# A change to a kernel

A Trainium2 kernel in Tile. Each change is traced through the code before it is run; then its result is given, and at the end why.

## The inputs

From the reference program:

~~~python
D_MODEL = 1024
BATCH = 1
SEQ = 512
DEPTH = 2
DEC_BATCH = 8
DEC_SEQ = 8
PAST_LEN = 4096
PAGE_SIZE = 128
N_META = 16
N_MIXERS = 2
N_LAYERS_A = (DEPTH + 1) // 2
N_LAYERS_B = DEPTH // 2
S5_WIDTH = D_MODEL
S5_GROUP = 16
S5_GROUPS = S5_WIDTH // S5_GROUP
S5_STATE = 64
RG_WIDTH = D_MODEL
RG_BLOCKS = 4
RG_BLOCK = RG_WIDTH // RG_BLOCKS
RG_CONV = 4
RG_C = 8.0
FF_WIDTH = 2816
FF_CONV = 3
DN_ALPHA = (2 * DEPTH) ** 0.25
DN_BETA = (8 * DEPTH) ** -0.25
LN_EPS = 1e-5
kernel_name = "s5_rglru_convffn_deepnorm_meta_step"
~~~

The reference program's inputs, by name, type and shape:

~~~text
x_prompt: float32 [1, 512, 1024]
x_sample: float32 [8, 8, 1024]
state_s5_re: float32 [1, 8, 64, 64]
state_s5_im: float32 [1, 8, 64, 64]
state_rg_h: float32 [1, 8, 1024]
state_rg_conv: float32 [1, 8, 3, 1024]
state_ffn_conv: float32 [2, 8, 2, 5632]
meta_tokens: float32 [16, 1024]
s5_w_in: float32 [1, 1024, 1024]
s5_lam_re: float32 [1, 64, 64]
s5_lam_im: float32 [1, 64, 64]
s5_log_step: float32 [1, 64]
s5_b_re: float32 [1, 64, 64, 16]
s5_b_im: float32 [1, 64, 64, 16]
s5_c_re: float32 [1, 64, 16, 64]
s5_c_im: float32 [1, 64, 16, 64]
s5_d: float32 [1, 1024]
s5_w_out: float32 [1, 1024, 2048]
rg_w_in: float32 [1, 1024, 2048]
rg_conv_w: float32 [1, 4, 1024]
rg_conv_b: float32 [1, 1024]
rg_w_gates: float32 [1, 4, 256, 512]
rg_b_gates: float32 [1, 2048]
rg_lam: float32 [1, 1024]
rg_w_out: float32 [1, 1024, 1024]
ffn_w_up: float32 [2, 1024, 5632]
ffn_conv_w: float32 [2, 3, 5632]
ffn_conv_b: float32 [2, 5632]
ffn_w_down: float32 [2, 2816, 1024]
ln_g: float32 [2, 2, 1024]
ln_b: float32 [2, 2, 1024]
~~~

## The kernel

This version passes the check below. Parts that the changes do not touch are left out, as marked.

~~~python
import math
from contextlib import ExitStack
import concourse.bass as bass
import concourse.tile as tile
from concourse import mybir
from concourse.masks import make_identity
F32 = mybir.dt.float32
F32R = mybir.dt.float32r
I32 = mybir.dt.int32
AF = mybir.ActivationFunctionType
ALU = mybir.AluOpType
P = 128
NT = 592
TP = 528
HALF = 296
C0 = 216
DM = 8
FT = 22
NP = 32
CH = 8
NK = 74
KP = 66
ALPHA = 4.0 ** 0.25
EPS = 1e-5
MAGIC = 1.5 * 2.0 ** 23
GROUPS = ((0, 8), (8, 15), (15, 22))
AHEAD = (8, 15)
NQ = 4
NG = 2 * NQ
SHARED = (2, 5, 7)
CENTER = 4
PJ0 = 5
S5_COLS = dict(lre=(0, 32), lim=(32, 64), ls=(64, 96), dsk=(96, 104), sre=(104, 360), sim=(360, 616),
               sst=(616, 1128))
S5_N0, S5_N = 104, 1128
SM_COLS = dict(fcw=(0, 264), fcb=(264, 352), rcw=(352, 384), rcb=(384, 392), bg=(392, 408), lam=(408, 416),
               lng=(416, 448), lnb=(448, 480), h0=(480, 544), rhist=(544, 736))
SM_N = 736
def ffn_keys(l):
    keys = []
    up = lambda q: [("up", l, q), ("up", l, q + FT)]
    done = 0
    for g, (k0, k1) in enumerate(GROUPS):
        while done < min(k1 + 1, FT):
            keys += up(done)
            done += 1
        keys += [("down", l, g, m) for m in range(DM)]
    return keys
def rg_keys():
    x = lambda n: [("rgin", DM + 2 * n), ("rgin", DM + 2 * n + 1)] if n < 4 else []
    gate = lambda n: [("rgin", 2 * n), ("rgin", 2 * n + 1)] if n < 4 else []
    keys = x(0) + x(1) + gate(0) + [("rgg", 0)]
    for n in range(1, 4):
        keys += x(n + 1) + [("rgg", n)] + gate(n)
    return keys + [("rgout", m) for m in range(DM)]
def trunk(tc, x, xn, s5p, s5bc, smp, fhist, w5i, w5o, wri, wrg, wro, wup, wdn, o_y, o_s5, o_rgh, o_rgc, o_ffc):
    nc = tc.nc
    V, G, A, T = nc.vector, nc.gpsimd, nc.scalar, nc.tensor
    with ExitStack() as ctx:
        cst = ctx.enter_context(tc.tile_pool(name="cst", bufs=1))
        wp = ctx.enter_context(tc.tile_pool(name="wp", bufs=1))
        hlp = ctx.enter_context(tc.tile_pool(name="hlp", bufs=1))
        rp = ctx.enter_context(tc.tile_pool(name="rp", bufs=1))
        RES = [rp.tile([P, NT], F32, name=f"res{m}") for m in range(DM)]
        pp = ctx.enter_context(tc.tile_pool(name="pp", bufs=1, space=bass.MemoryType.PSUM))
        order = [0, 1, 2, 3]
        def psum(i=None):
            i = order[0] if i is None else i
            order.remove(i)
            order.append(i)
            return pp.tile([P, 1024], F32, tag=f"mm{i}", name="mm")
# ... lines 72 to 92 left out
        at = {"load": 0, "hi": 0, "conv": 0, "get": 0}
        def load(to):
            while at["load"] < min(to, len(keys)):
                src, kk = source(keys[at["load"]])
                t = wp.tile([P, 8, P], F32, tag="wraw", name="wraw", bufs=3)
                nc.sync.dma_start(t[:, 0:kk, :], src)
                raw[at["load"]] = (t, kk)
                at["load"] += 1
        def convert_hi(to):
            while at["hi"] < min(to, len(keys)):
                t, kk = raw[at["hi"]]
                hi = wp.tile([P, 8, P], F32R, tag="whi", name="whi", bufs=4)
                A.activation(hi[:, 0:kk, :], t[:, 0:kk, :], AF.Copy)
                ready[at["hi"]] = [hi, None]
                at["hi"] += 1
        def convert_lo(to, eng=V):
            while at["conv"] < min(to, len(keys)):
                t, kk = raw.pop(at["conv"])
                hi = ready[at["conv"]][0]
                lo = wp.tile([P, 8, P], F32R, tag="wlo", name="wlo", bufs=4)
                eng.tensor_tensor(lo[:, 0:kk, :], t[:, 0:kk, :], hi[:, 0:kk, :].bitcast(F32), op=ALU.subtract)
                ready[at["conv"]][1] = lo
                at["conv"] += 1
        def pump(load_to, conv_to, eng=V):
            load(load_to)
            while at["conv"] < min(conv_to, len(keys)):
                convert_hi(at["conv"] + 1)
                convert_lo(at["conv"] + 1, eng)
        def weights(key, ahead=True, eng=V):
            i = at["get"]
            assert keys[i] == key, (keys[i], key)
            at["get"] += 1
            if ahead:
                pump(i + 5, i + 3, eng)
            return ready.pop(i)
        def mm3(out, w, k, xh, xl, start, stop):
            hi, lo = w
            T.matmul(out, hi[:, k, :], xh, start=start, stop=False)
            T.matmul(out, hi[:, k, :], xl, start=False, stop=False)
            T.matmul(out, lo[:, k, :], xh, start=False, stop=stop)
        def part(ps, w, srcs, cols, k0=0, k1=None, first=True, last=True, wk=0):
            k1 = len(srcs) if k1 is None else k1
            into(ps[:, C0 + cols[0]:C0 + cols[1]], w, srcs, cols, k0, k1, first, last, wk)
        def into(out, w, srcs, cols, k0, k1, first, last, wk=0):
            c0, c1 = cols
            for k in range(k0, k1):
                xh, xl = srcs[k]
                mm3(out, w, wk + k, xh[:, c0:c1], xl[:, c0:c1], first and k == k0, last and k == k1 - 1)
        def split(src, hi, lo, scols=slice(0, NT)):
            A.activation(hi[:, scols], src[:, scols], AF.Copy)
            V.tensor_tensor(lo[:, scols], src[:, scols], hi[:, scols].bitcast(F32), op=ALU.subtract)
        ident = cst.tile([P, P], F32, name="ident")
        make_identity(nc, ident)
        ones = cst.tile([P, P], F32, name="ones")
        V.memset(ones, 1.0 / 1024.0)
        sm = cst.tile([P, SM_N], F32, name="sm")
# ... lines 149 to 156 left out
        def hlpair():
            return (hlp.tile([P, NT], F32R, tag="hl", name="hi", bufs=16),
                    hlp.tile([P, NT], F32R, tag="hl", name="lo", bufs=16))
        def expm1_steps(pool, src, shape, name, both=True):
            def t(tag, dt=F32):
                return pool.tile(shape, dt, tag=f"ex_{tag}_{shape[1]}", name=f"{name}_{tag}")
# ... lines 163 to 181 left out
            ex = pool.tile(shape, F32, name=f"{name}_ex")
# ... lines 183 to 190 left out
            res = pool.tile(shape, F32, name=f"{name}_em1")
# ... lines 192 to 194 left out
        def expm1(*args):
            g = expm1_steps(*args)
            while True:
                try:
                    next(g)
                except StopIteration as end:
                    return end.value
        FULL = ((0, HALF), (HALF, NT))
        HX = [hlpair() for _ in range(DM)]
        GY, GL, GW = [None] * DM, {}, {}
        def glu_part(m, h, k1, ahead=True):
            if m not in GW:
                GW[m] = (weights(("s5out", m), ahead), weights(("s5out", m + DM), ahead))
            ps, k0 = GL.pop((m, h), None) or (psum(), 0)
            c0, c1 = FULL[h]
            for i, w in enumerate(GW[m]):
                for k in range(k0, k1):
                    mm3(ps[:, 512 * i:512 * i + HALF], w, k, GY[k][0][:, c0:c1], GY[k][1][:, c0:c1], k == 0, k == DM - 1)
            GL[m, h] = ps, k1
        with ExitStack() as c5:
            dp = c5.enter_context(tc.tile_pool(name="dp", bufs=1, space=bass.MemoryType.DRAM))
            s5 = c5.enter_context(tc.tile_pool(name="s5", bufs=1))
            sp0 = s5.tile([P, S5_N0], F32, name="sp0")
            nc.sync.dma_start(sp0, s5p[:, 0:S5_N0])
            sp1 = s5.tile([P, 2, NP, 8], F32, name="sp1")
            bB = s5.tile([P, DM, 2, NQ * 16], F32, name="bB")
            col = lambda n: sp0[:, S5_COLS[n][0]:S5_COLS[n][1]]
            lre, lim, ls, dsk = col("lre"), col("lim"), col("ls"), col("dsk")
            sb = s5.tile([P, 2 * CH - 1, 16], F32, name="lagsb")
            G.memset(sb[:, 0:CH - 1, :], 0.0)
            diag = s5.tile([P, 16], F32, name="diag")
# ... lines 226 to 228 left out
            bsts = [s5.tile([P, 2, NQ, 32], F32, name=f"bst{b}") for b in range(2)]
            for t in bsts:
                G.memset(t, 0.0)
            sel_a, sel_b = (s5.tile([P, NQ, 16, CH], F32, name=f"sel{n}") for n in range(2))
# ... lines 233 to 240 left out
            apr, api, nai = (s5.tile([P, NP, CH + 1], F32, name=f"ap{n}") for n in range(3))
            G.memset(apr[:, :, 0:1], 1.0)
            G.memset(api[:, :, 0:1], 0.0)
            def wide():
                return s5.tile([P, 2, HALF], F32, tag="t", name="t", bufs=4)
            stage = [RES[k] if k < 4 else wide().rearrange("p a t -> p (a t)") for k in range(DM)]
            def split_x(k, h):
                c = slice(HALF * h, HALF * h + HALF)
                nc.sync.dma_start(stage[k][:, c], x[k, :, c])
                A.activation(HX[k][0][:, c], stage[k][:, c], AF.Copy)
                V.tensor_tensor(HX[k][1][:, c], stage[k][:, c], HX[k][0][:, c].bitcast(F32), op=ALU.subtract)
            S = [P, NP]
            cnt = [0]
            def small(shape=None, dt=F32):
                cnt[0] += 1
                if shape is not None:
                    return s5.tile(shape, dt, name=f"pv{cnt[0]}")
                n, slots = cnt[0], NT // NP
                v = RES[DM - 1 - n // slots][:, NP * (n % slots):NP * (n % slots) + NP]
                return v if dt == F32 else v.bitcast(dt)
# ... lines 261 to 264 left out
            def tt(a, b, op, out):
                V.tensor_tensor(out, a, b, op=op)
            def parameters():
# ... lines 268 to 305 left out
                def cmul(a, n, o0):
                    shape = [P, NP, n]
                    ar, ai = (v[:, :, a:a + 1].to_broadcast(shape) for v in (apr, api))
                    xr, xi = (v[:, :, 1:1 + n] for v in (apr, api))
                    outr, outi = (v[:, :, o0:o0 + n] for v in (apr, api))
                    t = tc_[:, :, 0:n]
                    yield tt(ai, xi, ALU.mult, t)
                    yield tt(ar, xr, ALU.mult, outr)
                    yield tt(outr, t, ALU.subtract, outr)
                    yield tt(ai, xr, ALU.mult, t)
                    yield tt(ar, xi, ALU.mult, outi)
                    yield tt(outi, t, ALU.add, outi)
# ... lines 318 to 320 left out
                for r_, t in enumerate((apr, api)):
                    A.activation(apw[:, :, r_], t[:, :, 0:CH].rearrange("p (q i) j -> p q i j", i=NQ), AF.Copy)
                ph1, ph2, ph4 = small(None, I32), small(None, I32), small(None, I32)
                yield V.tensor_scalar(ph1, r, 2.0 ** 31 / math.pi, 2147483520.0, op0=ALU.mult, op1=ALU.min)
# ... lines 325 to 337 left out
                yield tt(nr, lim, ALU.mult, t0)
                yield tt(qi, t0, ALU.subtract, qi)
                yield tt(qi, den, ALU.mult, qi)
                yield V.tensor_scalar(nai, api, -1.0, None, op0=ALU.mult)
# ... lines 342 to 344 left out
            bb = s5.tile([P, DM, 2, NQ, 16], F32, name="bb")
            bT = bB.rearrange("p q a c -> p q (a c)")
            aT = s5.tile([P, DM // 2, P], F32, name="aT")
            apw = RES[4][:, 0:512].rearrange("p (q r i j) -> p q r i j", q=DM, r=2, i=NQ)
            def bbar(a0, a1):
                n = a1 - a0
                shape = [P, n, NQ, 16]
                t = wide()
                t1, t2 = (t[:, i, 0:64 * n].rearrange("p (q i h) -> p q i h", q=n, h=16) for i in range(2))
                qv = [v[:, NQ * a0:NQ * a1].rearrange("p (q i) -> p q i", i=NQ)[:, :, :, None].to_broadcast(shape)
                      for v in (qr, qi)]
                br, bi = (bB[:, a0:a1, a].rearrange("p q (i h) -> p q i h", h=16) for a in range(2))
                for (a, b, op), r in zip(((br, bi, ALU.subtract), (bi, br, ALU.add)), range(2)):
                    V.tensor_tensor(t1, a, qv[0], op=ALU.mult)
                    V.tensor_tensor(t2, b, qv[1], op=ALU.mult)
                    V.tensor_tensor(bb[:, a0:a1, r], t1, t2, op=op)
            sm8 = s5.tile([P, 2, NP, 8], F32, name="sm8")
            m8b = m8[:, :, None].to_broadcast([P, NP, 8])
            hold = s5.tile([P, NP, 2, 9], F32, name="hold")
            sxt = [s5.tile([P, 2, NQ, NK + 1], F32, name=f"sx{b}") for b in range(2)]
            for t in sxt:
                G.memset(t[:, :, :, 0:1], 0.0)
            U, XW, CC, BST, VV, BT, TOE = {}, {}, {}, {}, {}, {}, {}
            UT, UD, GD, PJ, PH, D0, ST = {}, {}, {}, {}, {}, {}, {}
            def by_group(dram):
                return dram.rearrange("c t -> (c t)").rearrange("(g p k) -> p g k", g=NG, k=NK)
            def project(m, h):
                if h == 0:
                    UT[m] = (weights(("s5in", m), False), s5.tile([P, NT], F32, tag="ut", name="ut", bufs=2))
                w, ut = UT[m]
                c0, c1 = FULL[h]
                ps = psum(3 if m < PJ0 and h else 0)[:, 0:HALF]
                for k in range(DM):
                    mm3(ps, w, k, HX[k][0][:, c0:c1], HX[k][1][:, c0:c1], k == 0, k == DM - 1)
                PJ[m, h] = ps
            def projected(m, h):
                c0, c1 = FULL[h]
                A.activation(UT[m][1][:, c0:c1], PJ.pop((m, h)), AF.Copy)
                if h == 1:
                    UD[m] = dp.tile([P, NT], F32, name=f"ud{m}")
                    nc.scalar.dma_start(UD[m], UT[m][1])
            def fetch_u(q):
                U[q] = s5.tile([P, NG, NK], F32, tag="u", name="u", bufs=3)
                nc.sync.dma_start(U[q], by_group(UD.pop(q)))
            def phases(a):
                n2 = 2 * NQ
                ph = s5.tile([P, NK, n2], I32, tag="ph", name="ph")
                V.tensor_copy(ph[:, 0, :], ph8[:, n2 * a:n2 * a + n2])
                n = 1
                while n < KP:
                    w = min(n, KP - n)
                    V.tensor_tensor(ph[:, n:n + w, :], ph[:, 0:w, :], ph[:, n - 1:n, :].to_broadcast([P, w, n2]),
                                    op=ALU.add)
                    n += w
                V.tensor_copy(ph[:, KP:NK, :], ph[:, 0:1, :].to_broadcast([P, NK - KP, n2]))
                pc = s5.tile([P, NK, n2], I32, tag="t", name="pc", bufs=4)
                V.tensor_tensor(pc.rearrange("p k q -> p (k q)"), ph.rearrange("p k q -> p (k q)"),
                                quarter.to_broadcast([P, NK * n2]), op=ALU.add)
                PH[a] = ph, pc
            def tables(a):
                for t, c in zip(PH.pop(a), (HALF, 0)):
                    for i in range(2):
                        A.activation(RES[2 * a + i][:, c:c + HALF].rearrange("p (q k) -> p q k", q=NQ),
                                     t[:, :, NQ * i:NQ * i + NQ].rearrange("p k i -> p i k"), AF.Sin,
                                     scale=2 * math.pi / 2.0 ** 32)
            def fetch_c(q):
                CC[q] = s5.tile([P, 256], F32, tag="bc", name="bc", bufs=2)
                nc.sync.dma_start(CC[q], s5bc[q, :, 128:384])
            def assemble(q):
                cc = CC[q].rearrange("p (a i g h) -> p a i g h", a=2, g=2, h=16)
                c = s5.tile([P, 2, NQ, 16], F32, tag="cq", name="cq", bufs=2)
                bst = bsts[q % 2]
                for g in range(2):
                    rows = slice(64 * g, 64 * g + 64)
                    A.activation(c[rows, 0], cc[rows, g, :, g, :], AF.Copy)
                    A.activation(c[rows, 1], cc[rows, 1 - g, :, g, :], AF.Copy, scale=-1.0)
                    for r in range(2):
                        A.activation(bst[rows, r, :, 16 * g:16 * g + 16], bb[rows, q, r], AF.Copy)
                CC[q] = c
            def turn(dst, srcs):
                pt = psum(2)
                for n, s_ in enumerate(srcs):
                    T.transpose(pt[:, n * P:(n + 1) * P], s_, ident)
                n = len(srcs)
                A.activation(dst, pt[:, 0:n * P].rearrange("p (n s) -> p n s", n=n), AF.Copy)
            def turn_b(a0, a1):
                turn(bT[:, a0:a1], [bb[:, q].rearrange("p r i h -> p (r i h)") for q in range(a0, a1)])
            def flip_b(q):
                BT[q] = s5.tile([P, 3, NQ * P], F32, tag="bt", name="bt")
                pt = psum(0).rearrange("p (r c) -> p r c", r=2)
                for i in range(NQ):
                    for r in range(2):
                        rows = slice(64 * r, 64 * r + 64)
                        T.matmul(pt[:, r, i * P:(i + 1) * P], sel_b[rows, i].rearrange("p h j -> p (h j)"),
                                 bT[rows, q, :], start=True, stop=True)
                A.activation(BT[q][:, 0:2], pt, AF.Copy)
                A.activation(BT[q][:, 2], pt[:, 1], AF.Copy, scale=-1.0)
            def spread(q):
                XW[q] = pt = psum(2).rearrange("p (r c) -> p r c", r=2)
                for i in range(NQ):
                    for r in range(2):
                        rows = slice(32 * (q % 2 * 2 + r), 32 * (q % 2 * 2 + r) + 32)
                        T.matmul(pt[:, r, i * P:(i + 1) * P], sel_a[rows, i].rearrange("p h j -> p (h j)"),
                                 aT[rows, q // 2, :], start=True, stop=True)
            def operators(q):
                b3, pt = BT.pop(q), XW[q]
                XW[q] = s5.tile([P, 2, 2, NQ * P], F32, tag="xw", name="xw")
                for r, part in enumerate((b3[:, 0:2], b3[:, 0:3:2])):
                    V.tensor_tensor(XW[q][:, r], part, pt[:, r:r + 1, :].to_broadcast([P, 2, NQ * P]), op=ALU.mult)
            def carries(q):
                c = CC[q]
                VV[q] = v = s5.tile([P, 4, NQ, CH, 16], F32, tag="v", name="v", bufs=2)
                sh = [P, NQ, CH, 16]
                for m, (a, b) in enumerate(((0, apr), (1, api), (0, nai), (1, apr))):
                    G.tensor_tensor(v[:, m], c[:, a, :, None, :].to_broadcast(sh),
                                    b[:, NQ * q:NQ * q + NQ, 1:CH + 1, None].to_broadcast(sh), op=ALU.mult)
            def lags(q):
                v, c, bst = VV[q], CC.pop(q), bsts[q % 2]
                pl = psum(2)
                for n in range(2):
                    for i in range(NQ):
                        T.matmul(pl[32 * i:32 * i + 32, 0:16], bst[:, n, i, :], c[:, n, i, :], start=n == 0, stop=n == 1)
                for n in range(4):
                    for i in range(NQ):
                        T.matmul(pl[32 * i:32 * i + 32, 16:P], bst[:, n // 2, i, :],
                                 v[:, n, i, 0:CH - 1, :].rearrange("p d h -> p (d h)"), start=n == 0, stop=n == 3)
                BST[q] = pl
            def windows(q):
                pl = BST.pop(q)
                A.activation(sb[:, CH:2 * CH - 1, :].rearrange("p d h -> p (d h)"), pl[:, 16:P], AF.Copy)
                V.scalar_tensor_tensor(sb[:, CH - 1, :], diag, dsk[:, q:q + 1], pl[:, 0:16],
                                       op0=ALU.mult, op1=ALU.add)
                TOE[q] = dp.tile([NG, P, P], F32, name=f"td{q}")
                src = bass.AP(tensor=sb.tensor, offset=sb.offset, ap=[sb.ap[0], [16, CH], [1, P]])
                nc.sync.dma_start(TOE[q].rearrange("g (h j) c -> (g h) j c", j=CH), src)
            def fetch_lags(q):
                lagged = s5.tile([P, NG, P], F32, tag="lagged", name="lagged", bufs=2)
                nc.sync.dma_start(lagged, TOE[q].rearrange("g p c -> p g c"))
                TOE[q] = lagged
            def decays(q):
                d0 = s5.tile([P, NQ, NK], F32, tag="d0", name="d0")
                A.activation(d0, m8[:, NQ * q:NQ * q + NQ, None].to_broadcast([P, NQ, NK]), AF.Copy)
                G.memset(d0[:, :, 0:1], 0.0)
                G.memset(d0[:, :, KP:NK], 0.0)
                D0[q] = d0
            def states(q):
                u, x_ = U[q], XW.pop(q)
                pb, pt = [], psum(1)
                for n, terms in enumerate(((x_[:, 0, 0], x_[:, 1, 1]), (x_[:, 1, 0], x_[:, 0, 1]))):
                    ps = pt[:, 512 * n:512 * n + HALF]
                    for i in range(NQ):
                        for t, w in enumerate(terms):
                            for g in range(2):
                                T.matmul(ps[64 * g:64 * g + 64, NK * i:NK * i + NK],
                                         w[:, P * i + 64 * g:P * i + 64 * g + 64], u[:, 2 * i + g, :],
                                         start=t == 0, stop=t == 1)
                    pb.append(ps)
                ST[q] = pb
            both = [P, 2, HALF]
            def scans(q):
                cs_ = RES[q].rearrange("p (a t) -> p a t", a=2)
                a, b = (v[:, None, :].to_broadcast(both) for v in ST.pop(q))
                m1, m2 = wide(), wide()
                V.tensor_tensor(m1, a, cs_, op=ALU.mult)
                V.tensor_tensor(m2, b, cs_, op=ALU.mult)
                V.tensor_tensor(m1[:, 0], m1[:, 0], m2[:, 1], op=ALU.add)
                V.tensor_tensor(m1[:, 1], m2[:, 0], m1[:, 1], op=ALU.subtract)
                v = m1.rearrange("p a (q k) -> p a q k", q=NQ)[:, :, :, KP:NK]
                V.tensor_tensor(v, v, sm8[:, :, NQ * q:NQ * q + NQ, :], op=ALU.add)
                d0 = D0.pop(q).rearrange("p q k -> p (q k)")
                for r in range(2):
                    V.tensor_tensor_scan(m1[:, r], d0, m1[:, r], 0.0, ALU.mult, ALU.add)
                ST[q] = m1, m2
            def turned(q):
                cs_ = RES[q].rearrange("p (a t) -> p a t", a=2)
                m1, m2 = ST.pop(q)
                m3 = wide()
                V.tensor_tensor(m2, m1[:, 0:1].to_broadcast(both), cs_, op=ALU.mult)
                V.tensor_tensor(m3, m1[:, 1:2].to_broadcast(both), cs_, op=ALU.mult)
                sx = sxt[q % 2]
                quad = lambda t: t.rearrange("p (q k) -> p q k", q=NQ)
                V.tensor_tensor(sx[:, 0, :, 1:NK + 1], quad(m2[:, 0]), quad(m3[:, 1]), op=ALU.subtract)
                V.tensor_tensor(sx[:, 1, :, 1:NK + 1], quad(m2[:, 1]), quad(m3[:, 0]), op=ALU.add)
            def ends(q):
                sx, n = sxt[q % 2], slice(NQ * q, NQ * q + NQ)
                A.activation(hold[:, n].rearrange("p n r s -> p r n s"), sx[:, :, :, KP:NK + 1], AF.Copy)
                A.activation(sx[:, :, :, KP:NK], sp1[:, :, n, :], AF.Copy)
            def outputs(q):
                v, toe, u, sx = VV.pop(q), TOE.pop(q), U.pop(q), sxt[q % 2]
                gu = s5.tile([P, NG, NK], F32, tag="gu", name="gu", bufs=2)
                pt = psum(3)
                ps = [pt[:, 512 * g:512 * g + HALF] for g in range(2)]
                at_ = lambda g, i: ps[g][:, NK * i:NK * i + NK]
                for i in range(NQ):
# ... lines 539 to 550 left out
                GD[q] = dp.tile([P, NT], F32, name=f"gd{q}")
                nc.scalar.dma_start(by_group(GD[q]), gu)
            def fetch_gy(q):
                gd = by_group(GD.pop(q)).rearrange("(j h) g k -> g h j k", j=CH)
                for g in range(NG):
                    (nc.sync, nc.scalar)[g % 2].dma_start(RES[q][16 * g:16 * g + 16, :].rearrange("p (j k) -> p j k", j=CH), gd[g])
            def run(f, q, *a):
                if 0 <= q < DM:
                    f(q, *a)
            def residual(m0, m1):
                for m in range(m0, m1):
                    nc.sync.dma_start(RES[m], xn[m])
            def split_gy(q, eng=V):
                GY[q] = hlpair()
                gy = RES[q].rearrange("p (j k) -> p k j", j=CH)
                hi, lo = (t.rearrange("p (k j) -> p k j", j=CH) for t in GY[q])
                A.activation(hi, gy, AF.Copy)
                eng.tensor_tensor(lo, gy, hi.bitcast(F32), op=ALU.subtract)
            ahead = parameters()
            def some(n):
                for _ in range(n):
                    next(ahead, None)
            def convert_next():
                convert_hi(at["conv"] + 1)
                convert_lo(at["conv"] + 1)
            proj = [(m, h) for m in range(PJ0, DM) for h in (0, 1)]
            def project_next():
                if proj:
                    project(*proj[0])
            def projected_next():
                if proj:
                    projected(*proj.pop(0))
            with tc.manual_schedule():
                some(24)
                for k in range(DM):
                    split_x(k, 0)
                    if k == 0:
                        load(1)
                        convert_next()
                    some(2)
                    if k == 3:
                        load(2)
                project(0, 0)
                convert_next()
                for k in range(DM):
                    split_x(k, 1)
                    some(3)
                nc.sync.dma_start(bB, s5bc[:, :, 0:128].rearrange("q p (a c) -> p q a c", a=2))
                nc.sync.dma_start(sp1, s5p[:, S5_COLS["sre"][0]:S5_COLS["sim"][1]].rearrange(
                    "p (r n s) -> p r n s", r=2, s=8))
                load(3)
                fetch_c(0)
                fetch_c(1)
                load(4)
                projected(0, 0)
                project(0, 1)
                convert_next()
                projected(0, 1)
                load(5)
                project(1, 0)
                projected(1, 0)
                some(40)
                project(1, 1)
                convert_next()
                projected(1, 1)
                some(200)
                bbar(0, 2)
                project(2, 0)
                turn(aT, [apw[:, 2 * n:2 * n + 2].rearrange("p q r i j -> p (q r i j)") for n in range(DM // 2)])
                projected(2, 0)
                turn_b(0, 2)
                convert_next()
                load(6)
                project(2, 1)
                projected(2, 1)
                phases(0)
                flip_b(0)
                spread(0)
                operators(0)
                project(3, 0)
                projected(3, 0)
                fetch_u(0)
                fetch_u(1)
                tables(0)
                assemble(0)
                G.tensor_tensor(sm8[:, 0], sp1[:, 0], m8b, op=ALU.mult)
                G.tensor_tensor(sm8[:, 1], sp1[:, 1], m8b, op=ALU.mult)
                carries(0)
                decays(0)
                project(3, 1)
                projected(3, 1)
                nc.sync.dma_start(sm, smp)
                fetch_c(2)
                convert_next()
                bbar(2, 5)
                flip_b(1)
                assemble(1)
                turn_b(2, 5)
                project(4, 0)
                projected(4, 0)
                project(4, 1)
                projected(4, 1)
                for s in range(DM):
                    last = s == DM - 1
                    if s:
                        run(fetch_u, s + 1)
                        run(fetch_c, s + 2)
                    load(min(at["conv"] + 3, 12))
                    states(s)
                    scans(s)
                    if last:
                        lags(s)
                        windows(s)
                    else:
                        project_next()
                        spread(s + 1)
                        operators(s + 1)
                        projected_next()
                    run(ends, s - 1)
                    run(outputs, s - 1)
                    run(fetch_gy, s - 2)
                    turned(s)
                    if not last:
                        run(carries, s + 1)
                        lags(s)
                        windows(s)
                    fetch_lags(s)
                    if at["conv"] < 12:
                        convert_next()
                    if s == 0:
                        phases(1)
                        tables(1)
                        phases(2)
                        tables(2)
                        bbar(5, 8)
                        phases(3)
                        tables(3)
                        turn_b(5, 8)
                    run(flip_b, s + 2)
                    run(assemble, s + 2)
                    run(decays, s + 1)
                    project_next()
                    projected_next()
                    run(split_gy, s - 3)
                    if s == 6:
                        GL[0, 0] = psum(0), 0
                        glu_part(0, 0, 4, False)
                a, b = DM - 2, DM - 1
                if at["conv"] < 12:
                    convert_next()
                glu_part(0, 0, 5, False)
                GL[0, 1] = psum(1), 0
                glu_part(0, 1, 5, False)
                ends(b)
                split_gy(a - 1)
                fetch_gy(a)
                residual(0, 4)
                outputs(b)
                load(15)
                GL[1, 0] = psum(2), 0
                glu_part(1, 0, 6, False)
                glu_part(0, 0, 6, False)
                glu_part(0, 1, 6, False)
                fetch_gy(b)
                split_gy(a)
                GL[1, 1] = psum(3), 0
                glu_part(1, 1, 6, False)
                for m in range(2):
                    for h in range(2):
                        glu_part(m, h, b, False)
                st = s5.tile([P, NP, 2, 9], F32, tag="gu", name="st", bufs=2)
# ... lines 722 to 725 left out
                residual(4, 7)
                split_gy(b)
                residual(7, 8)
        wk = ctx.enter_context(tc.tile_pool(name="wk", bufs=1))
        def tmp():
            return wk.tile([P, NT], F32, tag="tmp", name="tmp", bufs=11)
        def hltiles():
            return [(wk.tile([P, NT], F32R, tag="hb", name="hi", bufs=16),
                     wk.tile([P, NT], F32R, tag="hb", name="lo", bufs=16)) for _ in range(DM)]
        def stat(tag):
            return wk.tile([P, NT], F32, tag=tag, name=tag)
        class Norm:
            def __init__(self, i, scale=1.0):
                self.i, self.eps = i, scale * EPS
                self.s1, self.s2, self.last, self.rest = stat("s1"), stat("s2"), None, i > 0
            def add(self, m, c):
                cs_ = slice(*c)
                z = RES[m][:, cs_]
                if m == 0:
                    A.activation(self.s2[:, cs_], z, AF.Square)
# ... lines 746 to 753 left out
            def mean(self, c):
                self.total(self.pst[:, 0:c[1] - c[0]], self.s1, RES[DM - 1], c)
            def square(self, c):
                self.total(self.pst[:, 512:512 + c[1] - c[0]], self.s2, self.last, c)
            def total(self, out, s, last, c):
                cs_ = slice(*c)
                rest = c[1] == NT and self.rest
                T.matmul(out, ones, s[:, cs_], start=True, stop=not rest)
                if rest:
                    T.matmul(out, ones, last[:, cs_], start=False, stop=True)
# ... lines 764 to 779 left out
                def center(n):
                    for m in left[:n]:
                        V.tensor_tensor(RES[m][:, cs_], RES[m][:, cs_], mu, op=ALU.subtract)
                    del left[:n]
# ... lines 784 to 809 left out
            def low(self, m, c, hl):
                cs_ = slice(*c)
                hi, lo = hl[m]
                V.scalar_tensor_tensor(lo[:, cs_], RES[m][:, cs_], lnb[:, self.i, m:m + 1], hi[:, cs_].bitcast(F32),
                                       op0=ALU.add, op1=ALU.subtract)
            def applied(self, c, hl, out, between=None):
                for m in range(DM + 1):
                    if m < DM:
                        self.apply(m, c, hl, out)
                    if m and hl is not None:
                        self.low(m - 1, c, hl)
                    for f in (between or {}).get(m, ()):
                        f()
            def offsets(self, c0):
                for m in range(DM):
                    z = RES[m][:, c0:NT]
                    later.append((z, lnb[:, self.i, m:m + 1]))
        later = []
        def catch_up(n):
            for z, bm in later[:n]:
                G.tensor_scalar(z, z, bm, None, op0=ALU.add)
            del later[:n]
        def skewed(ms, prod, evac, norm, cols, hl, nxt, n, cuts, plan, slots=None, out=None, tail=4):
# ... lines 833 to 839 left out
            def pair(i, h):
                if slots is not None and i < 2:
                    ps = psum()
                    for j in (0, 1):
                        slots[end[i + 2 * j], h] = ps[:, 512 * j:512 * j + cols[h][1] - cols[h][0]]
# ... lines 845 to 867 left out
                def second(i):
                    evac(end[i], 1)
                    if tail == 4 and i == 1:
                        prod(end[3], 1, 0, n)
# ... lines 872 to 903 left out
        def whole(slots, m, cols):
            ps = psum()
            for h, (c0, c1) in enumerate(cols):
                slots[m, h] = ps[:, C0 + c0:C0 + c1]
            slots[m, None] = ps[:, C0 + cols[0][0]:C0 + cols[1][1]]
        scr = cst.tile([P, 1], F32, name="scr")
        V.memset(scr, 1.0)
        def convert(to, eng=V):
            convert_hi(to)
            convert_lo(to, eng)
        norm = Norm(0, 4.0)
        def glu_prod(m, h, k0, k1, ahead=True):
            if (m, h) == (1, 0):
                pump(16, 14)
            glu_part(m, h, k1, ahead)
        def glu_evac(m, h):
            ps = GL.pop((m, h))[0]
            cs_ = slice(HALF * h, HALF * h + HALF)
            t = tmp()
            A.activation(t[:, cs_], ps[:, 512:512 + HALF], AF.Tanh, scale=0.5)
            V.scalar_tensor_tensor(t[:, cs_], t[:, cs_], 1.0, ps[:, 0:HALF], op0=ALU.add, op1=ALU.mult)
            V.scalar_tensor_tensor(RES[m][:, cs_], RES[m][:, cs_], 2.0 * ALPHA, t[:, cs_], op0=ALU.mult, op1=ALU.add)
            norm.add(m, FULL[h])
# ... lines 927 to 932 left out
        def ffn(l, *args):
            with tc.tile_pool(name=f"ff{l}", bufs=1) as fp:
                return ffn_in(fp, l, *args)
        def ffn_in(fp, l, HL, u0, d0, i_norm, hl_out, opened, nxt, out):
            uc = ((u0, HALF), (HALF, NT))
            dc = ((d0, HALF), (HALF, NT))
            hist = fp.tile([P, 2 * FT, 8, 2], F32, name="hist")
# ... lines 940 to 942 left out
            th = fp.tile([P, 2 * FT, 8], F32, name="th")
# ... lines 944 to 947 left out
            stg = fp.tile([P, 2 * FT, 9, 2], F32, name="stg")
            acts = {}
            ups = dict(zip((0, FT, 1), opened))
            def conv(m):
                ps, _ = ups.pop(m)
                X = lambda a, b: ps[:, C0 + a:C0 + b]
# ... lines 954 to 967 left out
            def finish_pair(q, av):
                ag = conv(q + FT)
                A.activation(ag[:, d0:NT], ag[:, d0:NT], AF.Gelu_apprx_tanh)
                V.tensor_tensor(av[:, d0:NT], av[:, d0:NT], ag[:, d0:NT], op=ALU.mult)
                if q in AHEAD:
                    pair = tuple(fp.tile([P, NT], F32R, tag="act", name="act", bufs=4) for _ in range(2))
                else:
                    pair = hlpair()
                split(av, *pair, slice(d0, NT))
                acts[q] = pair
            def up_pair(q):
                for m in (q, q + FT):
                    if m not in ups:
                        ups[m] = (psum(), weights(("up", l, m)))
                        for c in uc:
                            part(*ups[m], HL, c)
                    if m == q:
                        av = conv(m)
                finish_pair(q, av)
            norm = Norm(i_norm)
            done = 0
            for g, (k0, k1) in enumerate(GROUPS):
# ... lines 990 to 996 left out
                def prod(m, h, k0, k1, ahead=True, src=src, g=g, held=held, slots=slots, n=n):
                    if m not in held:
                        held[m] = weights(("down", l, g, m), ahead)
                    into(slots[m, h], held[m], src, dc[h], k0, k1, k0 == 0, k1 == n)
                def evac(m, h=None, g=g, slots=slots):
                    c0, c1 = dc[h] if h is not None else (d0, NT)
                    z = RES[m][:, c0:c1]
                    X = slots.pop((m, h))
                    if g == 0:
                        V.scalar_tensor_tensor(z, z, ALPHA, X, op0=ALU.mult, op1=ALU.add)
                    else:
                        V.tensor_tensor(z, X, z, op=ALU.add)
                    if g == len(GROUPS) - 1:
                        norm.add(m, dc[h])
# ... lines 1011 to 1031 left out
        PLAN = {"late": lambda: convert_hi(at["conv"] + 2),
# ... lines 1033 to 1036 left out
        sc = lambda name, n: wk.tile([P, n], F32, name=name)
        al, em, uu, l1, e1 = sc("al", DM), None, sc("uu", DM), sc("l1", DM), sc("e1", DM)
        V.tensor_scalar(al, lam, -1.0, None, op0=ALU.mult)
        V.tensor_tensor(uu, al, lam, op=ALU.min)
# ... lines 1041 to 1045 left out
        V.scalar_tensor_tensor(uu, ey, 1.0, uu, op0=ALU.add, op1=ALU.mult)
        V.tensor_tensor(uu, uu, ey, op=ALU.add)
        V.tensor_tensor(l1, l1, uu, op=ALU.add)
        V.tensor_scalar(al, al, 0.0, None, op0=ALU.max)
        V.tensor_tensor(l1, l1, al, op=ALU.add)
        V.tensor_scalar(sp2, l1, 2.0, None, op0=ALU.mult)
        V.tensor_scalar(sp4, l1, -4.0, None, op0=ALU.mult)
        bgh = sc("bgh", 2 * DM)
        V.tensor_scalar(bgh, bg, 0.5, None, op0=ALU.mult)
        rh = smc("rhist").rearrange("p (m s k) -> p m s k", s=8, k=3)
        hc = wk.tile([P, DM, 8, 3], F32, name="hc")
# ... lines 1057 to 1063 left out
        rgc = wk.tile([P, DM, 9, 3], F32, name="rgc")
        rgh = wk.tile([P, DM, 9], F32, name="rgh")
        rgs = ExitStack()
        rg = rgs.enter_context(tc.tile_pool(name="rg", bufs=1))
        YH, XC, GT = [], {}, {}
        gcols = ((U1, HALF), (HALF, NT))
        def rg_x(m, ps):
            X = lambda a, b: ps[:, C0 + a:C0 + b]
            w = [rcw[:, m, k:k + 1] for k in range(4)]
            xc = rg.tile([P, NT], F32, tag="xc", name="xc", bufs=4)
# ... lines 1074 to 1083 left out
            hi = rg.tile([P, NT], F32R, tag="xs", name="xhi", bufs=8)
            lo = rg.tile([P, NT], F32R, tag="xs", name="xlo", bufs=8)
            split(xc, hi, lo)
            XC[m] = (xc, hi, lo)
        def rg_gate(m, ps):
            gt = rg.tile([P, NT], F32, tag="gt", name="gt", bufs=3)
            A.activation(gt[:, U1:NT], ps[:, C0 + U1:C0 + NT], AF.Gelu_apprx_tanh)
            GT[m] = gt
        def rg_lru(n):
# ... lines 1093 to 1095 left out
            for m in (2 * n, 2 * n + 1):
# ... lines 1097 to 1121 left out
                ini = wk.tile([P, 8], F32, tag="ini", name="ini", bufs=2)
# ... lines 1123 to 1129 left out
        def rg_out(n, hs):
            for m, t in zip((2 * n, 2 * n + 1), hs):
                (V if n else G).tensor_tensor(t[:, U1:NT], t[:, U1:NT], GT[m][:, U1:NT], op=ALU.mult)
                yh, yl = hlpair()
                split(t, yh, yl, slice(U1, NT))
                YH.append((yh, yl))
        first = dict(zip((DM, DM + 1, DM + 2), opened))
        def rg_pair(n, base, cols, done):
            for m in (2 * n, 2 * n + 1) if n < 4 else ():
                if base + m in first:
                    ps, _ = first.pop(base + m)
                else:
                    ps, w = psum(), weights(("rgin", base + m))
                    for c in cols:
                        part(ps, w, HL2, c)
                done(m, ps)
# ... lines 1146 to 1156 left out
        held, slots = {}, {}
        def ro_prod(m, h, k0, k1, ahead=True):
            if m not in held:
                held[m] = weights(("rgout", m), ahead)
            into(slots[m, h], held[m], YH, gcols[h], k0, k1, k0 == 0, k1 == DM)
        def ro_evac(m, h):
            c0, c1 = gcols[h]
            z = RES[m][:, c0:c1]
            V.scalar_tensor_tensor(z, z, ALPHA, slots.pop((m, h)), op0=ALU.mult, op1=ALU.add)
            norm.add(m, gcols[h])
# ... lines 1167 to 1181 left out
        def out_tile(m, c):
            n = c[1] - c[0]
            if m % 2 == 0:
                pairs[m // 2, c] = tmp()[:, 0:2 * n].rearrange("p (m t) -> p m t", m=2)
            return pairs[m // 2, c][:, m % 2]
        def store_out(m, c):
            nc.sync.dma_start(o_y[m - 1:m + 1, :, c[0] - 16:c[1] - 16].rearrange("m p t -> p m t"),
                              pairs.pop((m // 2, c)))
        ffn(1, HL3, U1, 16, 3, False, opened, (), out_tile)
def kernel(**inputs):
# ... lines 1192 to 1195 left out
    E = 1024
# ... lines 1197 to 1199 left out
    def tiled(w):
        k, m = w.shape
        return w.reshape(k // P, P, m // P, P).transpose(2, 1, 0, 3)
    def state(v):
        return v.reshape(NP, P, -1).transpose(1, 0, 2).reshape(P, -1)
    def stacked(re, im):
        return np.concatenate([re, im], 1).transpose(1, 0, 2)
# ... lines 1207 to 1218 left out
    def chan(v):
        v = v.reshape(v.shape[:-1] + (-1, P))
        return np.moveaxis(v, -1, 0)
# ... lines 1222 to 1242 left out
    for n, v in ins.items():
        v = np.ascontiguousarray(v)
        arrays[f"in_{n}"] = v
        args.append(nc.dram_tensor(f"in_{n}", v.shape, mybir.dt.from_np(v.dtype), kind="ExternalInput").ap())
    for n, s in outs.items():
        args.append(nc.dram_tensor(n, s, F32, kind="ExternalOutput").ap())
# ... lines 1249 to 1252 left out
    s5 = r["o_s5"].reshape(2, 64, 2 * NP, 9).transpose(0, 3, 2, 1)
# ... lines 1254 to 1261 left out
~~~

## The check

Each version is built for the chip and then run in the instruction-level simulator with its race detector on. The run must end, and the outputs must be finite and agree with the reference within bounds. A version can fail by a data race, a semaphore race, a deadlock, NaN or inf, wrong values, a read of memory that it has not written, or a refusal by the build. The simulator fills memory that was never written with NaN and refuses most reads of bytes that still belong to an earlier tile. Tile gives a tile its slot at its first write; tiles of one tag take their slots in the order in which the code first writes them, while other ready work may be reordered; a deadlock over slots is found when the kernel is built.

## Change 1, to the kernel above

~~~diff
--- before.py
+++ after.py
@@ -29,7 +29,6 @@
 NG = 2 * NQ
 SHARED = (2, 5, 7)
 CENTER = 4
-PJ0 = 5
 S5_COLS = dict(lre=(0, 32), lim=(32, 64), ls=(64, 96), dsk=(96, 104), sre=(104, 360), sim=(360, 616),
                sst=(616, 1128))
 S5_N0, S5_N = 104, 1128
@@ -365,7 +364,7 @@
             for t in sxt:
                 G.memset(t[:, :, :, 0:1], 0.0)
             U, XW, CC, BST, VV, BT, TOE = {}, {}, {}, {}, {}, {}, {}
-            UT, UD, GD, PJ, PH, D0, ST = {}, {}, {}, {}, {}, {}, {}
+            UT, UD, GD, PJ, PH, D0, ST, FL = {}, {}, {}, {}, {}, {}, {}, {}
             def by_group(dram):
                 return dram.rearrange("c t -> (c t)").rearrange("(g p k) -> p g k", g=NG, k=NK)
             def project(m, h):
@@ -373,7 +372,7 @@
                     UT[m] = (weights(("s5in", m), False), s5.tile([P, NT], F32, tag="ut", name="ut", bufs=2))
                 w, ut = UT[m]
                 c0, c1 = FULL[h]
-                ps = psum(3 if m < PJ0 and h else 0)[:, 0:HALF]
+                ps = psum(3 if h else 0)[:, 0:HALF]
                 for k in range(DM):
                     mm3(ps, w, k, HX[k][0][:, c0:c1], HX[k][1][:, c0:c1], k == 0, k == DM - 1)
                 PJ[m, h] = ps
@@ -437,6 +436,9 @@
                         rows = slice(64 * r, 64 * r + 64)
                         T.matmul(pt[:, r, i * P:(i + 1) * P], sel_b[rows, i].rearrange("p h j -> p (h j)"),
                                  bT[rows, q, :], start=True, stop=True)
+                FL[q] = pt
+            def flipped(q):
+                pt = FL.pop(q)
                 A.activation(BT[q][:, 0:2], pt, AF.Copy)
                 A.activation(BT[q][:, 2], pt[:, 1], AF.Copy, scale=-1.0)
             def spread(q):
@@ -560,12 +562,18 @@
             def residual(m0, m1):
                 for m in range(m0, m1):
                     nc.sync.dma_start(RES[m], xn[m])
-            def split_gy(q, eng=V):
+            def gy_views(q):
+                return RES[q].rearrange("p (j k) -> p k j", j=CH), [t.rearrange("p (k j) -> p k j", j=CH) for t in GY[q]]
+            def gy_hi(q):
                 GY[q] = hlpair()
-                gy = RES[q].rearrange("p (j k) -> p k j", j=CH)
-                hi, lo = (t.rearrange("p (k j) -> p k j", j=CH) for t in GY[q])
+                gy, (hi, lo) = gy_views(q)
                 A.activation(hi, gy, AF.Copy)
-                eng.tensor_tensor(lo, gy, hi.bitcast(F32), op=ALU.subtract)
+            def gy_lo(q):
+                gy, (hi, lo) = gy_views(q)
+                V.tensor_tensor(lo, gy, hi.bitcast(F32), op=ALU.subtract)
+            def split_gy(q):
+                gy_hi(q)
+                gy_lo(q)
             ahead = parameters()
             def some(n):
                 for _ in range(n):
@@ -573,13 +581,9 @@
             def convert_next():
                 convert_hi(at["conv"] + 1)
                 convert_lo(at["conv"] + 1)
-            proj = [(m, h) for m in range(PJ0, DM) for h in (0, 1)]
-            def project_next():
-                if proj:
-                    project(*proj[0])
-            def projected_next():
-                if proj:
-                    projected(*proj.pop(0))
+            def projection(m, h):
+                project(m, h)
+                projected(m, h)
             with tc.manual_schedule():
                 some(24)
                 for k in range(DM):
@@ -596,107 +600,114 @@
                     split_x(k, 1)
                     some(3)
                 nc.sync.dma_start(bB, s5bc[:, :, 0:128].rearrange("q p (a c) -> p q a c", a=2))
+                load(3)
                 nc.sync.dma_start(sp1, s5p[:, S5_COLS["sre"][0]:S5_COLS["sim"][1]].rearrange(
                     "p (r n s) -> p r n s", r=2, s=8))
-                load(3)
-                fetch_c(0)
-                fetch_c(1)
                 load(4)
                 projected(0, 0)
                 project(0, 1)
                 convert_next()
+                fetch_c(0)
+                fetch_c(1)
+                load(5)
                 projected(0, 1)
-                load(5)
-                project(1, 0)
-                projected(1, 0)
-                some(40)
-                project(1, 1)
+                some(15)
+                projection(1, 0)
+                some(10)
+                projection(1, 1)
                 convert_next()
-                projected(1, 1)
+                load(6)
                 some(200)
                 bbar(0, 2)
-                project(2, 0)
+                projection(2, 0)
                 turn(aT, [apw[:, 2 * n:2 * n + 2].rearrange("p q r i j -> p (q r i j)") for n in range(DM // 2)])
-                projected(2, 0)
                 turn_b(0, 2)
                 convert_next()
-                load(6)
-                project(2, 1)
-                projected(2, 1)
+                load(7)
                 phases(0)
+                projection(2, 1)
                 flip_b(0)
+                flipped(0)
                 spread(0)
                 operators(0)
-                project(3, 0)
-                projected(3, 0)
                 fetch_u(0)
-                fetch_u(1)
                 tables(0)
+                projection(3, 0)
+                convert_next()
+                load(8)
                 assemble(0)
+                carries(0)
                 G.tensor_tensor(sm8[:, 0], sp1[:, 0], m8b, op=ALU.mult)
                 G.tensor_tensor(sm8[:, 1], sp1[:, 1], m8b, op=ALU.mult)
-                carries(0)
                 decays(0)
-                project(3, 1)
-                projected(3, 1)
+                projection(3, 1)
+                convert_next()
+                flip_b(1)
+                flipped(1)
+                bbar(2, 5)
+                assemble(1)
+                fetch_c(2)
                 nc.sync.dma_start(sm, smp)
-                fetch_c(2)
-                convert_next()
-                bbar(2, 5)
-                flip_b(1)
-                assemble(1)
+                projection(4, 0)
                 turn_b(2, 5)
-                project(4, 0)
-                projected(4, 0)
-                project(4, 1)
-                projected(4, 1)
+                projection(4, 1)
                 for s in range(DM):
                     last = s == DM - 1
-                    if s:
-                        run(fetch_u, s + 1)
-                        run(fetch_c, s + 2)
+                    run(ends, s - 1)
+                    run(fetch_u, s + 1)
+                    run(fetch_c, s + 3)
                     load(min(at["conv"] + 3, 12))
+                    if s + 1 < DM and s:
+                        flipped(s + 1)
+                    if at["conv"] < 12:
+                        convert_hi(at["conv"] + 1)
+                    run(gy_hi, s - 3)
                     states(s)
                     scans(s)
                     if last:
                         lags(s)
                         windows(s)
                     else:
-                        project_next()
                         spread(s + 1)
                         operators(s + 1)
-                        projected_next()
-                    run(ends, s - 1)
+                    if s == 0:
+                        projection(5, 0)
+                        projection(5, 1)
+                    if s == 1:
+                        projection(7, 0)
                     run(outputs, s - 1)
                     run(fetch_gy, s - 2)
                     turned(s)
+                    run(decays, s + 1)
                     if not last:
                         run(carries, s + 1)
                         lags(s)
                         windows(s)
                     fetch_lags(s)
+                    run(assemble, s + 2)
+                    run(flip_b, s + 2)
                     if at["conv"] < 12:
-                        convert_next()
+                        convert_lo(at["hi"])
                     if s == 0:
                         phases(1)
                         tables(1)
+                        convert_next()
+                        projection(6, 0)
+                        bbar(5, 8)
                         phases(2)
                         tables(2)
-                        bbar(5, 8)
+                        projection(6, 1)
+                        turn_b(5, 8)
                         phases(3)
                         tables(3)
-                        turn_b(5, 8)
-                    run(flip_b, s + 2)
-                    run(assemble, s + 2)
-                    run(decays, s + 1)
-                    project_next()
-                    projected_next()
-                    run(split_gy, s - 3)
+                    if s == 1:
+                        projection(7, 1)
+                    run(gy_lo, s - 3)
                     if s == 6:
                         GL[0, 0] = psum(0), 0
                         glu_part(0, 0, 4, False)
                 a, b = DM - 2, DM - 1
-                if at["conv"] < 12:
+                while at["conv"] < 12:
                     convert_next()
                 glu_part(0, 0, 5, False)
                 GL[0, 1] = psum(1), 0
~~~

### Trace

1. The diff, in order.
 - `PJ0` is dropped, and `project` uses `psum(3 if h else 0)` for every m.
 - A dictionary `FL` is added. `flip_b` now ends with `FL[q] = pt`, and a new `flipped(q)` makes the two ACT copies from that PSUM tile (tag mm0) into `BT[q]` (tag "bt").
 - `split_gy` becomes `gy_hi` plus `gy_lo` (tag "hl"). `projection` replaces `project_next`/`projected_next`.
 - In the prologue, loads, `fetch_c`, projections, converts and `flip_b`/`flipped` pairs move.
 - In the loop over s, `ends`, `fetch_u`, `fetch_c(s+3)`, `flipped(s+1)`, `gy_hi` and the converts move. Projections 5 to 7 get fixed places. `assemble` and `flip_b` for s+2 now stand before the `s == 0` block.
 - The closing `if` on converts becomes a `while`.

2. Removed name: is `PJ0` still read? Its printed readers were `project` and `proj`, and both change. `split_gy` keeps a callable form and is called after the loop with one argument. Closed.

3. Weight slots in the prologue: "wraw" has 3, "whi" and "wlo" have 4 each.
 - `load(4)` fills index 3 into the slot of index 0, already converted.
 - `load(5)` follows the convert of index 2, and index 4 takes the slot of index 1.
 - Index 3 is converted before `load(6)`, index 4 before `load(7)`, index 5 before `load(8)`.
 - The hi of index 4 takes the slot of index 0, last read by `project(0, 1)`. Index 5 takes that of 1 after `projection(1, 1)`, and index 6 that of 2 after `projection(2, 1)`.
 Each reuse stands after the last reader in the code. Closed up to conv = 7.

4. Weight slots in the loop.
 - s=0: `load(10)` puts 8 and 9 into the slots of 5 and 6, both converted. `convert_hi(8)` takes the hi slot of 3, read out by `projection(3, 1)`. `convert_lo(at["hi"])` finishes index 7, and `convert_next()` makes index 8 in the slot of 4. conv = 9.
 - s=1: `load(12)` puts 10 and 11 into the slots of 7 and 8. Hi of 9 takes the slot of 5, whose projections ran at s=0.
 - s=2: index 10 takes the slot of 6. s=3: index 11 takes the slot of 7, last read by `projection(7, 1)` at s=1. conv = 12.
 At s=4 and after, both guards are false, and the `while` makes no trip. Closed.

5. Small tags.
 - "bc", 2 slots: at s=0 `fetch_c(3)` takes the slot of CC[1], read by `assemble(1)` in the prologue. At s=4 `fetch_c(7)` takes that of CC[5], assembled at s=3.
 - "u", 3 slots: `fetch_u(s+1)` reuses U[s-2], whose `outputs` ran in iteration s-1.
 - "cq" and `bsts`: `assemble(s+2)` comes after `lags(s)`, the last reader of both.
 - "d0": `decays(s+1)` follows `scans(s)`.
 - "v": `carries(s+1)` follows `outputs(s-1)`.
 - "hl": `gy_hi(0)` first runs at s=3, after the last read of HX at s=1.
 All close on code order.

6. Data order: does `ends(s-1)` at the head of s have its input? `turned(s-1)` wrote `sxt` in the previous iteration, and `outputs(s-1)` still follows `ends`. `bbar(2, 5)` precedes `turn_b(2, 5)` and also `assemble(2)`; `bbar(5, 8)` at s=0 precedes `assemble(5)` at s=3. `fetch_u(1)` follows `projected(1, 1)`. Closed.

7. PSUM tag mm0. `psum(i)` returns a tile with `tag=f"mm{i}"` from pool `pp` with `bufs=1`, so each tag has one slot of [128, 1024] fp32, 4 KiB, two banks. The question is whether any mm0 tile is first written while an earlier mm0 tile still has a reader later in the code.
 - Prologue: `flip_b(0)` and `flipped(0)` are adjacent, as are those of 1. `projection` evacuates at once. Clear.
 - s=1: `flipped(2)` near the head, then `projection(7, 0)` on mm0, evacuated, then `flip_b(3)` on mm0; afterwards only `projection(7, 1)`, on mm3. `flipped(3)` opens s=2. Clear.
 - s=2 to 5: one `flip_b(s+2)` at the tail, and no other mm0 user before `flipped`. Clear. At s=6 no `flip_b(8)` runs, and `GL[0, 0]` takes mm0 after `flipped(7)`.
 - s=0 needs its own step.

8. Iteration s=0, mm0 in code order.
 - `projection(5, 0)`: written and evacuated.
 - `run(flip_b, s + 2)` is `flip_b(2)`. Its 8 matmuls write tile X in mm0, and `FL[2] = pt`. No read of X happens here.
 - Inside `if s == 0:` comes `projection(6, 0)`. `psum(0)` gives tile Y, tag mm0, and `mm3(ps, ...)` first writes it on TensorE.
 - `projected(6, 0)` reads Y on ACT.
 - The readers of X, `A.activation(BT[q][:, 0:2], pt, AF.Copy)` and the next line, come only at s=1 through `if s + 1 < DM and s: flipped(s + 1)`. At s=0 that guard is false, so `flipped(2)` cannot have run earlier.

9. Consequence. Y needs the slot that X holds, and X is released only after `flipped(2)`. TensorE therefore stops at the first matmul of `projection(6, 0)`. On ACT, the copy in `projected(6, 0)` stands ahead of `flipped(2)` and waits for those matmuls. The Trainium skill's PSUM page says the ScalarE queue is strict FIFO, so once issued in that order the later copies cannot pass. The cycle is: Y's matmul → release of X → `flipped(2)` → `projected(6, 0)` → Y's matmul.

10. Could the ACT copies be moved ahead to break it? The block is under `with tc.manual_schedule():`, whose name and hand-interleaved body point to the written order. `flipped(2)` has no input that depends on projection 6: "bt" was freed by `operators(1)` at s=0. A scheduler free to reorder could thus escape, but nothing printed lets it. Overwriting X silently is not the expected form either, because Tile gives a slot only after release.

11. Forecast: the weight, SBUF and data orders all close. The fault met first is the single mm0 slot at s=0, where `projection(6, 0)` is written between `flip_b(2)` and `flipped(2)`. A slot deadlock found at build is expected; the remaining doubt is how strictly the manual schedule keeps the ACT order.

Verdict before the run: it deadlocks (chance of passing: 8 in 100).

### Result

The version deadlocked.

~~~text
DeadlockException: Deadlock detected!
Tile mm_971 (needed by I-972, InstMatmult from kernel.py::129) is waiting for a slot of tag 'mm0' of pool 'pp' (bufs=1); all of that tag's slots are held by mm_939.
Tile ph_1053 (needed by I-1054, InstTensorCopy from kernel.py::391) is waiting for a slot of tag 'ph' (without tag= or offset=, a tile's tag is its name) of pool 's5' (bufs=1); all of that tag's slots are held by ph_1004.
If the tiles on a line above must be live at the same time, raise bufs= for their tag or give some of them another tag.
  line 1260, in kernel: with tile.TileContext(nc) as tc:
~~~

## Trying a fix

Step 8 found this: `mm_939` is `flip_b(2)`'s tile, `mm_971` that of `projection(6, 0)`. The second line follows: `ph_1053`, from `phases(3)`, waits for `ph_1004`, whose reader `tables(2)` stands behind `projected(6, 0)`. `flip_b` must follow the last mm0 projection.

~~~diff
--- before.py
+++ after.py
@@ -686,5 +686,4 @@
                     fetch_lags(s)
                     run(assemble, s + 2)
-                    run(flip_b, s + 2)
                     if at["conv"] < 12:
                         convert_lo(at["hi"])
@@ -701,4 +700,5 @@
                         phases(3)
                         tables(3)
+                    run(flip_b, s + 2)
                     if s == 1:
                         projection(7, 1)
~~~

At s=0 `projection(6, 0)` now writes and evacuates mm0 before `flip_b(2)` takes it, and the next mm0 user is `flipped(2)` at s=1. At s=1 only `projection(7, 1)` follows, on mm3. `bT` for q=2 is already turned, and later iterations keep one flip at a time. No tile or tag is added. The remaining risk is a second fault in a left-out part that the build stop hid. Chance of passing: 89 in 100.

The patched version passed the check.

The run confirms that the slot cycle is gone; the patched version was not run on a chip. The patch cures the fault for the check and gives up only issuing `flip_b(2)` ahead of the `s == 0` block. "`flip_b` must follow the last mm0 projection" is too strong: `flipped(2)` before `projection(6, 0)` would also free the slot and keep the early flip. Both hunks make one move, tested together.

## Why change 1 failed

Tag `mm0` has one slot, by `bufs=1` in pool `pp`, and a tile holds it until its last reader. A first write to the next tile of the tag cannot stand between an earlier tile's writes and its readers when those readers are queued behind that write's own work. Before the change, `flip_b` made both copies itself, so mm0 was read out before the next projection.

On a chip. The build stops while the instructions are being ordered, so no program exists and nothing reaches a chip.

The trace in hindsight. The forecast was right. Steps 8 and 9 decided it and hold. The recount agrees: 8 matmuls, one 4 KiB slot, seven converts before the loop, conv 9 after s=0 and 12 after s=3. The doubt in step 10, whether the ACT copies could be moved ahead, is settled: the build did not move them and stopped. That step rested partly on the name `manual_schedule`. Step 9 cites ScalarE's hardware FIFO, while the message shows the cycle already at build. The waiting `ph` tile was not forecast; it follows from the same stall. The patched version passed, so the closed steps hid no second fault that the check finds.

To carry over. When a helper that fills a PSUM tile is split from the copies that read it, list every first write to that tag between the two halves, trip by trip, special first-trip blocks and guards included. With `bufs=1`, one such write before the reader, with the reader queued behind work that needs that write, stops the build.
